# A change to a kernel

A Trainium2 kernel in Tile. Each change is traced through the code before it is run; then its result is given, and at the end why.

## The inputs

From the reference program:

~~~python
D_MODEL = 2048
BATCH = 1
SEQ = 512
DEPTH = 1
CHUNK = 64
D_MIX = D_MODEL
ATTN_WIDTH = D_MIX // 2
SSD_WIDTH = D_MIX - ATTN_WIDTH
ATTN_HEAD_DIM = 128
ATTN_Q_HEADS = ATTN_WIDTH // ATTN_HEAD_DIM
ATTN_KV_HEADS = 2
ROPE_THETA = 500000.0
ROPE_PARTIAL_DIV = 4
IDX_HEADS = 16
IDX_HEAD_DIM = 64
IDX_TOPK_MAX = 256
Q_BLOCK = 128
SSD_HEAD_DIM = 64
SSD_HEADS = SSD_WIDTH // SSD_HEAD_DIM
SSD_GROUPS = 4
SSD_HEADS_PER_GROUP = SSD_HEADS // SSD_GROUPS
SSD_STATE = 128
SSD_CONV = 4
SSD_CHUNK = CHUNK
SSD_XBC_WIDTH = SSD_WIDTH + 2 * SSD_GROUPS * SSD_STATE
DEEPNORM_ALPHA = (2.0 * DEPTH) ** 0.25
DEEPNORM_BETA = (8.0 * DEPTH) ** -0.25
LN_EPS = 1e-5
RMS_EPS = 1e-5
IN_WIDTHS = (
    ATTN_Q_HEADS * ATTN_HEAD_DIM,
    ATTN_KV_HEADS * ATTN_HEAD_DIM,
    ATTN_KV_HEADS * ATTN_HEAD_DIM,
    ATTN_WIDTH,
    IDX_HEADS * IDX_HEAD_DIM,
    IDX_HEAD_DIM,
    IDX_HEADS,
    SSD_WIDTH,
    SSD_XBC_WIDTH,
    SSD_HEADS,
)
IN_TOTAL = sum(IN_WIDTHS)
VALUE_COL = 2
def setup_inputs(seed=0):
    out = dict(first_inputs(seed))
    for name, value in second_inputs(seed + 1).items():
        if name != "x":
            out[name + "_2"] = value
    return out
def setup_inputs(seed=0):
    import zlib
    import numpy as np
    out = dict(_drawn_inputs(seed))
    spreads = {}
    factors = {'conv_b': 7.585,
     'ln_b': 3.834,
     'norm1_g_2': 5.291,
     'gm_norm_g_2': 8.0,
     'gm_bs_2': 4.269,
     'q_norm_g_2': 8.0,
     'k_norm_g_2': 8.0,
     'out_norm_g_2': 6.091,
     'norm2_g_2': 4.954,
     'b_group_2': 8.0,
     'b_route_2': 8.0}
    for name, (base, spread) in spreads.items():
        noise = np.random.default_rng([zlib.crc32(name.encode()), seed]).standard_normal(out[name].shape)
        drawn = base * np.exp(spread * noise) if base else spread * noise
        out[name] = __import__('jax').numpy.asarray(drawn.astype(out[name].dtype))
    for name, factor in factors.items():
        out[name] = (out[name] * factor).astype(out[name].dtype)
    return out
~~~

## The kernel

This version passes the check below. Parts that the changes do not touch are left out, as marked.

~~~python
import numpy as np
import concourse.bacc as bacc
import concourse.bass as bass
import concourse.bass_isa as bass_isa
import concourse.tile as tile
from concourse import mybir
from concourse.bass_utils import run_bass_kernel_spmd
F32 = mybir.dt.float32
F32R = mybir.dt.float32r
BF16 = mybir.dt.bfloat16
I32 = mybir.dt.int32
AF = mybir.ActivationFunctionType
OP = mybir.AluOpType
AX = mybir.AxisListType
PSUM = bass.MemoryType.PSUM
DRAM = bass.MemoryType.DRAM
S, D = 512, 2048
KT = 16
# ... lines 19 to 23 left out
class Kern:
# ... lines 25 to 29 left out
    def split(self, src, tag, shape=None, lo_eng=None, pool=None):
        nc, p = self.nc, pool or self.strm
        shape = shape or list(src.shape)
        hi = p.tile(shape, F32R, tag=tag + 'h', name=tag + 'h')
        lo = p.tile(shape, F32R, tag=tag + 'l', name=tag + 'l')
        self.split_into(hi, lo, src, lo_eng)
        return hi, lo
    def split_into(self, hi, lo, src, lo_eng=None):
        nc = self.nc
        nc.scalar.copy(hi, src)
        (lo_eng or nc.vector).tensor_tensor(lo, src, hi.bitcast(F32), OP.subtract)
    def wchunk(self, src, n=512):
        raw = self.strm.tile([128, 2, n], F32, tag='raw', name='raw', bufs=4)
        self.nc.sync.dma_start(raw, src)
        self.nlo = getattr(self, 'nlo', 0) + 1
        return self.split(raw, 'w', lo_eng=self.nc.gpsimd if self.nlo % 2 else None)
# ... lines 46 to 52 left out
    def sps(self):
        return self.pss.tile([128, 512], F32, tag='s', name='s')
    def t_part(self, ps, w, op, kc, first, last):
        for j, pj in enumerate(ps):
            for kk in range(2):
                c = slice(j * 128, j * 128 + 128)
                self.mm3(pj, (w[0][:, kk, c], w[1][:, kk, c]),
                         (op[kc][0][:, kk, :], op[kc][1][:, kk, :]),
                         first and kk == 0, last and kk == 1)
    def r_part(self, ps, w, op, kc, first, last, cols=slice(0, 512), toks=range(4)):
        for j in toks:
            for kk in range(2):
                t = slice(j * 128, j * 128 + 128)
# ... lines 66 to 77 stand in the diff
        y = self.small.tile([128, n], F32, tag='rs_y%d' % n, name='rs_y')
        t = self.small.tile([128, n], F32, tag='rs_t%d' % n, name='rs_t')
        yi = y.bitcast(I32)
        nc.vector.tensor_scalar(yi, m.bitcast(I32), 1, None, OP.logical_shift_right)
        nc.vector.tensor_scalar(yi, yi, -1, 0x5f3759df, OP.mult, OP.add)
        for _ in range(3):
            nc.vector.tensor_tensor(t, y, y, OP.mult)
            nc.vector.scalar_tensor_tensor(t, t, -0.5, m, OP.mult, OP.mult)
            nc.vector.scalar_tensor_tensor(y, t, 1.5, y, OP.add, OP.mult)
        return y
    def transposes(self, out, ins):
        for i, x in enumerate(ins):
            self.nc.tensor.transpose(out[:, i * 128:(i + 1) * 128], x, self.ident)
    def build(self):
        tc, nc, a = self.tc, self.nc, self.a
        with tc.tile_pool(name='const', bufs=1) as self.const, \
                tc.tile_pool(name='small', bufs=2) as self.small, \
                tc.tile_pool(name='strm', bufs=3) as self.strm, \
                tc.tile_pool(name='dram', bufs=1, space=DRAM) as self.dram, \
# ... lines 97 to 105 stand in the diff
                self.xr_cm = tc.tile_pool(name='xr', bufs=1, side='right', reuse_waits='tile')
                self.xr = self.xr_cm.__enter__()
                self.phase_b()
            if self.stop != 'x1':
                with tc.tile_pool(name='mx', bufs=1, reuse_waits='tile') as self.mx:
                    self.gather()
                    self.m0_cm.__exit__(None, None, None)
                    self.experts()
            self.xr_cm.__exit__(None, None, None)
    def constants(self):
        nc, a = self.nc, self.a
        self.cst = self.const.tile([128, a['cst'].shape[1]], F32, name='cst')
        nc.sync.dma_start(self.cst, a['cst'])
        self.ident = self.cst[:, 0:128]
        self.mask_le = self.cst[:, 128:256]
        self.mask_lt = self.cst[:, 256:384]
# ... lines 122 to 152 stand in the diff
        kw = dict(bufs=1, side='right', reuse_waits='tile')
        op = []
        ps_small = self.sps()
        ps0 = [self.gps() for _ in range(4)]
        for kc in range(8):
            raw = self.strm.tile([128, 2, 512], F32, tag='raw', name='raw', bufs=4)
            nc.sync.dma_start(raw, a['xT'][kc])
            o = self.op_tiles(kc)
            self.split_into(o[0], o[1], raw)
            op.append(o)
            w = self.wchunk(a['w_small'][kc], 128)
            self.t_part([ps_small], w, op, kc, kc == 0, kc == 7)
            w = self.wchunk(a['w_in'][0, kc])
            self.t_part(ps0, w, op, kc, kc == 0, kc == 7)
        self.opx = op
        vec = pa.tile([128, a['vec_a'].shape[1]], F32, name='vec_a')
        nc.sync.dma_start(vec, a['vec_a'])
        self.convw = vec[:, 0:80].rearrange('p (t k) -> p t k', k=5)
        self.normw = vec[:, 80:88]
        self.hv = pa.tile([16, 2], F32, name='hv')
        nc.sync.dma_start(self.hv, a['head_vec'])
# ... lines 174 to 180 stand in the diff
            nc.sync.dma_start(tabq, a['tab_q'])
            mask = [at.tile([128, 128 * (i + 1)], F32, name='mask%d' % i) for i in range(4)]
            nc.vector.memset(mask[0], 0.0)
            nc.vector.memset(mask[0][0:64, 64:128], NEG)
            kT = [at.tile([128, 512], F32, name='kT%d' % j) for j in range(2)]
            vh = at.tile([128, 4, 256], F32R, name='vh')
            vl = at.tile([128, 4, 256], F32R, name='vl')
            with tc.tile_pool(name='ix', **kw) as ix:
                self.small_block(ix, ps_small)
# ... lines 190 to 202 stand in the diff
                    for i in range(4):
                        self.attend(a2, g, i, qT, kT[g], vh, vl, mask[i], oT[g])
        z = []
        for b in range(2):
            ps = self.gemm('R', a['w_in'][5 + b], op)
# ... lines 208 to 230 stand in the diff
            for c in range(8):
                o = self.op_tiles(c)
                src = self.mixs[:, 2 * c:2 * c + 2, :] if c < 4 else oT[c // 2 - 2][:, (c % 2) * 2:(c % 2) * 2 + 2, :]
# ... lines 234 to 239 stand in the diff
        for kc in range(8):
            w = self.wchunk(self.a['w_in'][2, kc])
            self.t_part(ps[0:2], (w[0][:, :, 0:256], w[1][:, :, 0:256]), op, kc, kc == 0, kc == 7)
            for j in range(4):
                for kk in range(2):
                    t = slice(j * 128, j * 128 + 128)
                    o = ps[2 + j // 2][:, (j % 2) * 256:(j % 2) * 256 + 256]
                    self.mm3(o, (op[kc][0][:, kk, t], op[kc][1][:, kk, t]),
                             (w[0][:, kk, 256:512], w[1][:, kk, 256:512]),
                             kc == 0 and kk == 0 and j % 2 == 0, kc == 7 and kk == 1 and j % 2 == 1)
        for j in range(2):
            nc.scalar.copy(kT[j], ps[j])
# ... lines 252 to 261 left out
    def small_block(self, ix, ps):
        nc = self.nc
        self.kidx = ix.tile([64, 512], F32, name='kidx')
        nc.scalar.copy(self.kidx, ps[0:64])
        nc.scalar.copy(self.dt, ps[64:80])
        w = ix.tile([16, 512], F32, name='widx')
        nc.scalar.activation(w, ps[96:112], AF.Copy, scale=1.0 / 32.0)
        pt = self.sps()
        for i in range(4):
            nc.tensor.transpose(pt[:, i * 16:(i + 1) * 16], w[:, i * 128:(i + 1) * 128], self.ident[0:16, 0:16])
        self.wrow = self.pa.tile([128, 4, 16], F32, name='wrow')
        nc.scalar.copy(self.wrow, pt[:, 0:64].rearrange('p (i h) -> p i h', h=16))
    def dt_block(self, tmp):
        nc, pa, hv, dt = self.nc, self.pa, self.hv, self.dt
# ... lines 276 to 280 left out
        nc.scalar.activation(e, e, AF.Exp, scale=-1.0)
# ... lines 282 to 294 left out
        an = pa.tile([16, 1], F32, name='an')
# ... lines 296 to 305 left out
        self.ac_d = self.dram.tile([16, 512], F32, name='ac_d')
        nc.sync.dma_start(self.ac_d, ac)
        pt = self.sps()
# ... lines 309 to 311 left out
            nc.tensor.transpose(pt[:, 64 + i * 16:64 + (i + 1) * 16], ac[:, sl], self.ident[0:16, 0:16])
        self.dtr = pa.tile([128, 4, 16], F32, name='dtr')
        self.acr = pa.tile([128, 4, 16], F32, name='acr')
        nc.scalar.copy(self.dtr, pt[:, 0:64].rearrange('p (i h) -> p i h', h=16))
        nc.scalar.copy(self.acr, pt[:, 64:128].rearrange('p (i h) -> p i h', h=16))
        self.eac = pa.tile([128, 4, 16], F32, name='eac')
        nc.scalar.activation(self.eac, self.acr, AF.Exp)
        self.D('dtr', self.dtr)
        self.D('acr', self.acr)
    def conv_block(self, g, ps):
# ... lines 322 to 333 stand in the diff
                                               acc[:, d:], OP.mult, OP.add)
            nc.scalar.activation(u, acc, AF.Silu)
            out.append(u)
        return out
    def ssd_group(self, g, xbc, z):
        nc, p = self.nc, self.ssd
        hs = slice(g * 4, g * 4 + 4)
        bT, cT = xbc[2], xbc[3]
        xs = p.tile([128, 4, 256], F32, name='xs')
        for j in range(2):
            pt = self.sps()
            self.transposes(pt, [xbc[j][:, c * 128:(c + 1) * 128] for c in range(4)])
            nc.scalar.copy(xs[:, :, j * 128:(j + 1) * 128], pt.rearrange('p (c f) -> p c f', c=4))
        br = p.tile([128, 4, 128], F32, name='br')
        pt = self.sps()
        self.transposes(pt, [bT[:, c * 128:(c + 1) * 128] for c in range(4)])
        nc.scalar.copy(br, pt.rearrange('p (c f) -> p c f', c=4))
# ... lines 351 to 355 left out
        nc.vector.tensor_tensor(dec, alast, self.acr[:, :, hs], OP.subtract)
# ... lines 357 to 359 left out
        nc.vector.tensor_tensor(m, m, acs.to_broadcast([128, 4, 4, 128]), OP.subtract)
# ... lines 361 to 363 left out
        pc = self.sps()
        for c in range(4):
            sl = slice(c * 128, (c + 1) * 128)
            nc.tensor.matmul(pc[:, sl], lhsT=bT[:, sl], rhs=cT[:, sl], start=True, stop=True)
        nc.vector.tensor_tensor(cb, pc.rearrange('p (c l) -> p c l', c=4),
                                self.mask_le[:, None, :].to_broadcast([128, 4, 128]), OP.mult)
        for h in range(4):
            nc.vector.tensor_tensor(m[:, h], m[:, h], cb, OP.mult)
        x4 = xs.rearrange('p c (h d) -> p c h d', h=4)
        xdt = p.tile([128, 4, 4, 64], F32, name='xdt')
        nc.vector.tensor_tensor(xdt, x4, self.dtr[:, :, hs][:, :, :, None].to_broadcast([128, 4, 4, 64]), OP.mult)
# ... lines 375 to 381 stand in the diff
                c = cc * 2 + c2
                for h in range(4):
                    o = c2 * 256 + h * 64
                    nc.tensor.matmul(py[:, o:o + 64], lhsT=m[:, h, c, :], rhs=xdt[:, c, h, :], start=True, stop=True)
            nc.vector.tensor_tensor(y[:, cc * 2:cc * 2 + 2, :], py.rearrange('p (c f) -> p c f', c=2),
                                    xs[:, cc * 2:cc * 2 + 2, :], OP.add)
        hst = None
        for c in range(3):
            pst = self.sps()
            nc.tensor.matmul(pst[:, 0:256], lhsT=br[:, c, :], rhs=xdd[:, c].rearrange('p h d -> p (h d)'), start=True, stop=True)
            hn = p.tile([128, 4, 64], F32, tag='hst', name='hst', bufs=2)
            st = pst[:, 0:256].rearrange('p (h d) -> p h d', h=4)
            if hst is None:
                nc.scalar.copy(hn, st)
            else:
                nc.vector.tensor_tensor(hn, hst, cdec[:, c, :, None].to_broadcast([128, 4, 64]), OP.mult)
                nc.vector.tensor_tensor(hn, hn, st, OP.add)
            hst = hn
            nc.tensor.matmul(pst[:, 256:512], lhsT=cT[:, (c + 1) * 128:(c + 2) * 128], rhs=hst.rearrange('p h d -> p (h d)'),
                             start=True, stop=True)
            yo = p.tile([128, 4, 64], F32, tag='yo', name='yo', bufs=2)
            nc.vector.tensor_tensor(yo, pst[:, 256:512].rearrange('p (h d) -> p h d', h=4),
                                    self.eac[:, c + 1, hs][:, :, None].to_broadcast([128, 4, 64]), OP.mult)
            nc.vector.tensor_tensor(y[:, c + 1, :], y[:, c + 1, :], yo.rearrange('p h d -> p (h d)'), OP.add)
# ... lines 406 to 412 stand in the diff
        r = self.rsqrt(ss, 4)
        for c in range(4):
            nc.vector.tensor_scalar(y[:, c, :], y[:, c, :], r[:, c:c + 1], None, OP.mult)
        for j in range(2):
            pt = self.sps()
            self.transposes(pt, [y[:, c, j * 128:(j + 1) * 128] for c in range(4)])
            k = g * 2 + j
            nc.scalar.activation(self.mixs[:, k, :], pt, AF.Copy, scale=self.normw[:, k:k + 1])
    def op_tiles(self, c):
        return (self.op.tile([128, 2, 512], F32R, name='oph%d' % c, tag='oph%d' % c),
                self.op.tile([128, 2, 512], F32R, name='opl%d' % c, tag='opl%d' % c))
    def indexer(self, ix, score, ps):
# ... lines 425 to 431 left out
        for p in (0, 64):
            nc.scalar.copy(khh[p:p + 64], k)
            nc.vector.tensor_tensor(kll[p:p + 64], k, khh[0:64].bitcast(F32), OP.subtract)
        for b in range(2):
            if b == 1:
                ps = self.gemm('T', a['w_in'][1], op)
            for j in range(4):
                q = ix.tile([128, 512], F32, tag='qi', name='qi', bufs=4)
                nc.scalar.copy(q, ps[j])
                self.rope(q, tab, SHUF_I, 128, ix)
                for half in range(2):
# ... lines 443 to 445 left out
                    nc.scalar.copy(st[me], q[me])
                    nc.vector.tensor_tensor(st[ot], q[me], st[me].bitcast(F32), OP.subtract)
                    for i in (1, 2, 3):
                        n = 128 * (i + 1)
                        pl = self.sps()
# ... lines 451 to 461 left out
    def topk(self, at, score):
        nc = self.nc
        for i in (1, 2, 3):
            for _ in range(16):
# ... lines 466 to 471 left out
    def attend(self, a2, g, i, qT, kT, vh, vl, mask, oT):
# ... lines 473 to 475 left out
        ps = []
        for h in range(4):
            sp = self.sps()
# ... lines 479 to 487 left out
            ps.append(p)
        po = self.sps()
        for kb in range(i + 1):
            pt = self.sps()
            self.transposes(pt, [p[:, kb * 128:(kb + 1) * 128] for p in ps])
            t = self.split(pt, 'pT', pool=a2)
            d = slice(g * 128, g * 128 + 128)
            self.mm3(po, (vh[:, kb, d], vl[:, kb, d]), t, kb == 0, kb == i)
        nc.scalar.copy(oT[:, :, ts], po.rearrange('p (h f) -> p h f', h=4))
    def row_bcast(self, pool, src, n, name):
        t = pool.tile([128, n], F32, name=name)
        self.nc.sync.dma_start(t, src.broadcast_to([128, n]))
        return t
    def rows_to_op(self, x, ops, i):
        nc = self.nc
        for b in range(len(ops) // 2):
            pt = self.sps()
            self.transposes(pt, [x[:, (4 * b + j) * 128:(4 * b + j + 1) * 128] for j in range(4)])
            for u in range(2):
                src = pt[:, u * 256:(u + 1) * 256].rearrange('p (k t) -> p k t', k=2)
                o = ops[2 * b + u]
                ts = slice(i * 128, i * 128 + 128)
                self.split_into(o[0][:, :, ts], o[1][:, :, ts], src)
    def phase_b(self):
# ... lines 512 to 518 stand in the diff
            lnb = self.row_bcast(ln, a['ln_b'], 2048, 'lnb')
            g1 = self.row_bcast(ln, a['norm1_g'], 2048, 'g1')
            s1 = self.row_bcast(ln, self.mod[:, 2048:4096], 2048, 's1')
            nc.vector.scalar_tensor_tensor(g1, s1, 1.0, g1, OP.add, OP.mult)
# ... lines 523 to 530 stand in the diff
                    nc.vector.bn_stats(st[:, i, b, :], r[:, i, c])
            oph = [self.op_tiles(c) for c in range(8)]
            for i in range(4):
                mv = ln.tile([128, 2], F32, tag='mv', name='mv', bufs=2)
                nc.vector.bn_aggr(mv, st[:, i].rearrange('p b s -> p (b s)'))
                nc.vector.tensor_scalar(mv[:, 1:2], mv[:, 1:2], 1e-5, None, OP.add)
                rs = self.rsqrt(mv[:, 1:2], 1)
                t = ln.tile([128, 2048], F32, tag='t', name='t', bufs=2)
                nc.vector.scalar_tensor_tensor(t, r[:, i, :], mv[:, 0:1], lng, OP.subtract, OP.mult)
                nc.vector.scalar_tensor_tensor(r[:, i, :], t, rs, lnb, OP.mult, OP.add)
                ss = ln.tile([128, 1], F32, tag='ss', name='ss', bufs=2)
# ... lines 542 to 550 left out
        with tc.tile_pool(name='b2', **kw) as b2:
            self.mixer2(b2, oph)
        self.m0_cm = tc.tile_pool(name='m0', **kw)
        self.m0 = self.m0_cm.__enter__()
        self.route()
        self.D('x2', r)
    def head_norm(self, pool, x, g, out, scale=1.0 / 128, eps=1e-6):
        nc = self.nc
        ss = pool.tile([128, 4], F32, tag='hn_ss', name='hn_ss', bufs=2)
        jk = pool.tile([128, 128], F32, tag='hn_jk', name='hn_jk')
        for h in range(4):
            nc.scalar.activation(jk, x[:, h * 128:(h + 1) * 128], AF.Square, accum_out=ss[:, h:h + 1])
        nc.vector.tensor_scalar(ss, ss, scale, eps, OP.mult, OP.add)
        rs = self.rsqrt(ss, 4)
        for h in range(4):
            c = slice(h * 128, h * 128 + 128)
            nc.vector.scalar_tensor_tensor(out[:, c], x[:, c], rs[:, h:h + 1], g[h], OP.mult, OP.mult)
    def mixer2(self, b2, op):
        tc, nc, a, r = self.tc, self.nc, self.a, self.r
# ... lines 570 to 580 stand in the diff
        tri = b2.tile([128, 128], F32R, name='tri')
        nc.vector.tensor_scalar(one, self.ident, 0.0, 1.0, OP.mult, OP.add)
        nc.vector.tensor_scalar(tri, self.mask_lt, -1.0, 1.0, OP.mult, OP.add)
        neg = b2.tile([128, 128], F32, name='neg')
        nc.vector.tensor_scalar(neg, self.mask_lt, -NEG, NEG, OP.mult, OP.add)
        o = b2.tile([128, 4, 512], F32, name='o2')
        with tc.tile_pool(name='sb', **kw) as sb:
            qk = []
            for b, g in ((0, gq), (1, gk)):
                ps = self.gemm('R', a['w_in_2'][b], op)
                xT = sb.tile([128, 4, 512], F32, name='qkT%d' % b)
                for i in range(4):
                    t = b2.tile([128, 512], F32, tag='row', name='row', bufs=3)
                    self.head_norm(b2, ps[i], [g] * 4, t)
                    pt = self.sps()
                    self.transposes(pt, [t[:, h * 128:(h + 1) * 128] for h in range(4)])
                    nc.scalar.copy(xT[:, :, i * 128:(i + 1) * 128], pt.rearrange('p (h t) -> p h t', h=4))
                qk.append(xT)
            ps = self.gemm('R', a['w_in_2'][2], op)
            v = sb.tile([128, 4, 512], F32, name='v2')
            for i in range(4):
                nc.scalar.copy(v[:, i, :], ps[i])
            for h in range(4):
# ... lines 604 to 609 stand in the diff
                t = b2.tile([128, 512], F32, tag='row', name='row', bufs=3)
                vn = b2.tile([128, 512], F32, tag='row', name='vn', bufs=3)
                nc.scalar.activation(t, ps[i], AF.Gelu)
                self.head_norm(b2, t, [gm[:, h * 128:(h + 1) * 128] for h in range(4)], vn)
                pt = self.sps()
                for g in range(4):
                    c = slice(g * 128, g * 128 + 128)
                    nc.tensor.matmul(pt[:, c], lhsT=ws[:, g, :], rhs=vn[:, c], start=True, stop=True)
                for g in range(4):
                    c = slice(g * 128, g * 128 + 128)
                    nc.vector.tensor_scalar(sg[:, i, c], pt[:, c], bs[:, g:g + 1], None, OP.add)
            ps = self.gemm('R', a['w_in_2'][4], op)
            opy = [self.op_tiles(c) for c in range(4)]
            for i in range(4):
                t = b2.tile([128, 512], F32, tag='row', name='row', bufs=3)
                self.head_norm(b2, o[:, i, :], [go[:, 512 + h * 128:512 + (h + 1) * 128] for h in range(4)], t)
                self.rows_to_op(t, opy[0:2], i)
            for i in range(4):
                t = b2.tile([128, 512], F32, tag='row', name='row', bufs=3)
                vn = b2.tile([128, 512], F32, tag='row', name='vn', bufs=3)
                nc.scalar.activation(t, ps[i], AF.Gelu)
                nc.vector.tensor_tensor(t, t, sg[:, i, :], OP.mult)
                self.head_norm(b2, t, [go[:, h * 128:(h + 1) * 128] for h in range(4)], vn)
                self.rows_to_op(vn, opy[2:4], i)
# ... lines 634 to 641 stand in the diff
            z = b2.tile([128, n], F32, tag='z%d' % kb, name='z')
            e = b2.tile([128, 512], F32, tag='e', name='e', bufs=2)[:, 0:n]
            nc.vector.tensor_scalar(z, pz[:, 0:n], SCALE, None, OP.mult)
            nc.scalar.activation(e, z, AF.Abs)
            nc.scalar.activation(e, e, AF.Exp, scale=-1.0)
# ... lines 647 to 671 stand in the diff
                nc.tensor.matmul(po[:, i * 128:(i + 1) * 128], lhsT=zs[kb][:, (i - kb) * 128:(i - kb + 1) * 128],
                                 rhs=v[:, kb, h * 128:(h + 1) * 128], start=kb == 0, stop=kb == i)
        nc.scalar.copy(o[:, :, h * 128:(h + 1) * 128], po.rearrange('p (i d) -> p i d', i=4))
    def route(self):
        nc, a, r, m0 = self.nc, self.a, self.r, self.m0
        gate = self.row_bcast(m0, self.mod[:, 4096:6144], 2048, 'gate1')
        col = m0.tile([128, 3, KT], F32, name='col')
        nc.sync.dma_start(col[:, 0, :], a['norm2_g'].rearrange('o (k p) -> p (o k)', p=128))
        nc.sync.dma_start(col[:, 1, :], self.mod[:, 8192:10240].rearrange('o (k p) -> p (o k)', p=128))
        nc.sync.dma_start(col[:, 2, :], self.mod[:, 6144:8192].rearrange('o (k p) -> p (o k)', p=128))
        nc.vector.scalar_tensor_tensor(col[:, 0, :], col[:, 1, :], 1.0, col[:, 0, :], OP.add, OP.mult)
        wr = m0.tile([128, KT, 36], F32, name='wr')
        nc.sync.dma_start(wr, a['w_route'])
        ws = m0.tile([128, KT, 36], F32, name='wrs')
        nc.vector.tensor_tensor(ws, wr, col[:, 0, :, None].to_broadcast([128, KT, 36]), OP.mult)
        br = m0.tile([1, 36], F32, name='br2')
        nc.sync.dma_start(br, a['b_route'])
        pc = self.sps()
        for k in range(KT):
            nc.tensor.matmul(pc[0:1, 0:36], lhsT=col[:, 2, k:k + 1], rhs=wr[:, k, :], start=k == 0, stop=k == KT - 1)
# ... lines 692 to 694 left out
        gs = self.row_bcast(m0, a['norm2_g'], 2048, 'g2')
        sh = self.row_bcast(m0, self.mod[:, 8192:10240], 2048, 's2')
        nc.vector.scalar_tensor_tensor(gs, sh, 1.0, gs, OP.add, OP.mult)
        nc.sync.dma_start(sh, self.mod[:, 6144:8192].broadcast_to([128, 2048]))
        lg = self.sps()
        ss = m0.tile([128, 4, 4], F32, name='ss2')
        for b in range(4):
            ps = self.gemm('R', a['w_out_2'][b], self.opy, nk=4)
            for i in range(4):
# ... lines 704 to 708 left out
                pt = self.sps()
                self.transposes(pt, [r[:, i, b * 512 + j * 128:b * 512 + (j + 1) * 128] for j in range(4)])
                xt = m0.tile([128, 512], F32, tag='xt', name='xt', bufs=2)
                nc.scalar.copy(xt, pt)
                for j in range(4):
                    k = b * 4 + j
                    nc.tensor.matmul(lg[:, i * 36:(i + 1) * 36], lhsT=xt[:, j * 128:(j + 1) * 128], rhs=ws[:, k, :],
                                     start=k == 0 and i == 0, stop=k == KT - 1 and i == 3)
# ... lines 717 to 724 left out
        self.h2 = self.dram.tile([512, 2048], F32, name='h2')
# ... lines 726 to 730 left out
        def new(name, n, dt=F32):
            return m0.tile([128, 4, n], dt, name=name)
        def bc(x, n):
            return x.to_broadcast([128, 4, n])
        iota = self.iota32[:, None, :].to_broadcast([128, 4, 32])
        iota_p = self.iota32p[:, None, :].to_broadcast([128, 4, 32])
        def first_max(x, n, oh, v, tag):
            e = new('e' + tag, n)
            ix = new('ix' + tag, 1)
# ... lines 740 to 745 left out
        G, gv, gd, pg = new('G', 4), new('gv', 1), new('gd', 4), new('pg', 1)
        first_max(gl, 4, G, gv, 'g')
        nc.vector.tensor_tensor(gd, gl, bc(gv, 4), OP.subtract)
# ... lines 749 to 751 left out
        el = new('el', 32)
        nc.vector.tensor_scalar(G, G, 1.0e30, NEG, OP.mult, OP.add)
        nc.vector.tensor_tensor(el.rearrange('p i (g e) -> p i g e', g=4), L[:, :, 4:36].rearrange('p i (g e) -> p i g e', g=4),
                                G[:, :, :, None].to_broadcast([128, 4, 4, 8]), OP.add)
        O1, O2, v1, v2 = new('O1', 32), new('O2', 32), new('v1', 1), new('v2', 1)
# ... lines 757 to 761 left out
        nc.vector.tensor_tensor(v2, v2, v1, OP.subtract)
# ... lines 763 to 767 left out
        mb = new('mb', 32, BF16)
# ... lines 769 to 773 left out
        pr = self.sps()
# ... lines 775 to 777 left out
        T = new('T', 32)
# ... lines 779 to 784 left out
        one = m0.tile([128, 32], F32, name='one32')
        nc.vector.memset(one, 1.0)
        st = m0.tile([128, 32], F32, name='start')
        nc.vector.tensor_tensor_scan(st, one, cnt, 0.0, OP.mult, OP.add)
        nc.vector.tensor_tensor(st, st, cnt, OP.subtract)
        pos = new('pos', 32)
        nc.vector.tensor_tensor(pos, pr[:, 0:128].rearrange('p (i e) -> p i e', i=4), off[:, 0:4, :], OP.add)
        nc.vector.tensor_tensor(pos, pos, st[:, None, :].to_broadcast([128, 4, 32]), OP.add)
# ... lines 793 to 804 left out
        self.tok = self.dram.tile([1024, 1], I32, name='tok')
# ... lines 806 to 810 left out
    def overflow_table(self, st, cnt):
        nc, m0 = self.nc, self.m0
        P = 8
# ... lines 814 to 816 left out
        one = m0.tile([P, 32], F32, name='nbone')
        v = m0.tile([P, 8], F32, name='nbv')
        nc.vector.memset(one, 1.0)
# ... lines 820 to 822 left out
        nc.vector.tensor_tensor_scan(t, one, nb, 0.0, OP.mult, OP.add)
# ... lines 824 to 827 left out
        nc.vector.tensor_tensor(v[:, 1:2], self.tokid[0:P, 0:1], v[:, 1:2], OP.subtract)
# ... lines 829 to 835 left out
        nc.vector.tensor_tensor(v[:, 3:4], v[:, 3:4], v[:, 1:2], OP.subtract)
# ... lines 837 to 842 left out
        self.ovf = self.dram.tile([P, 8], I32, name='ovf')
# ... lines 844 to 846 left out
    def gather(self):
        nc, m0 = self.nc, self.m0
        self.xg = self.mx.tile([128, KT, 1152], F32, name='xg')
# ... lines 850 to 852 left out
        for s in range(8):
# ... lines 854 to 856 left out
            for b in range(4):
                pt = self.sps()
# ... lines 859 to 863 left out
                else:
                    nc.scalar.copy(dst, src)
    def reg(self, ap, engines, hi):
        return self.nc.values_load(ap, engines=engines, min_val=0, max_val=hi,
# ... lines 868 to 872 left out
    def expert(self, ex, e, start, cnt=None, rows=None):
        nc, a = self.nc, self.a
        win = []
        for c in range(4):
            hi = ex.tile([128, 4, 128], F32R, tag='xh%d' % c, name='xh')
            lo = ex.tile([128, 4, 128], F32R, tag='xl%d' % c, name='xl')
            src = self.xg[:, 4 * c:4 * c + 4, bass.ds(start, 128)]
            nc.scalar.copy(hi, src)
            nc.vector.tensor_tensor(lo, src, hi.bitcast(F32), OP.subtract)
            win.append((hi, lo))
        pg = self.sps()
        for c in range(8):
            w = self.wchunk(self.pick(a['w_gu'], e, c))
            for kk in range(2):
                k = 2 * c + kk
                hi, lo = win[k // 4]
                self.mm3(pg, (hi[:, k % 4, :], lo[:, k % 4, :]), (w[0][:, kk, :], w[1][:, kk, :]), k == 0, k == KT - 1)
        h = ex.tile([128, 256], F32, tag='h', name='h', bufs=2)
        nc.scalar.activation(h, pg[:, 0:256], AF.Silu)
        nc.vector.tensor_tensor(h, h, pg[:, 256:512], OP.mult)
        pt = self.sps()
# ... lines 894 to 902 left out
        if rows is not None:
# ... lines 904 to 908 left out
    def experts(self):
        tc, nc, a, r = self.tc, self.nc, self.a, self.r
        kw = dict(bufs=1, side='right', reuse_waits='tile')
        E = mybir.EngineType
        self.ys = self.dram.tile([1152, 2048], F32, name='ys')
        with tc.tile_pool(name='ex', **kw) as ex:
            self.gate2 = self.row_bcast(ex, self.mod[:, 10240:12288], 2048, 'gate2')
# ... lines 916 to 937 left out
            for i in range(4):
                y = []
                for k in range(2):
# ... lines 941 to 943 left out
                    y.append(t)
# ... lines 945 to 948 left out
def _np(x):
    return np.asarray(x)
def _pack(w, n=512):
    K, N = w.shape
    return np.ascontiguousarray(w.reshape(K // 256, 2, 128, N // n, n).transpose(3, 0, 2, 1, 4))
def prep(i):
    f = np.float32
    o = {}
    x = _np(i['x'])[0]
    o['x'] = x.reshape(4, 128, 2048)
    o['xT'] = np.ascontiguousarray(x.reshape(512, 8, 2, 128).transpose(1, 3, 2, 0))
    st = np.cumsum((0,) + IN_W)
    w = _np(i['w_in'])[0]
    q, k, v, za, qi, ki, wi, zs, xbc, dt = [w[:, st[j]:st[j + 1]] for j in range(10)]
    sm = np.zeros((2048, 128), f)
# ... lines 964 to 967 left out
    cw, cb = _np(i['conv_w'])[0], _np(i['conv_b'])[0]
    c5 = np.concatenate([cw, cb[None]], 0)
    gx = [np.r_[g * 256:(g + 1) * 256, 1024 + g * 128:1024 + (g + 1) * 128, 1536 + g * 128:1536 + (g + 1) * 128]
          for g in range(4)]
    blocks = [qi[:, :512], qi[:, 512:], np.concatenate([k, v], 1), q[:, :512], q[:, 512:], zs[:, :512], zs[:, 512:]]
    blocks += [xbc[:, s] for s in gx] + [za[:, :512], za[:, 512:]]
    o['w_in'] = np.stack([_pack(b)[0] for b in blocks])
    gxa = np.concatenate(gx)
    va = np.zeros((128, 88), f)
    va[:, 0:80] = c5[:, gxa].reshape(5, 16, 128).transpose(2, 1, 0).reshape(128, 80)
    va[:, 80:88] = _np(i['ssd_norm_w'])[0].reshape(8, 128).T
    o['vec_a'] = va
    o['head_vec'] = np.ascontiguousarray(np.stack([_np(i['dt_bias'])[0], _np(i['a_log'])[0]], 1))
    o['d_skip'] = _np(i['d_skip'])
    p = np.arange(128)
    i32 = np.tile(np.arange(32)[None], (128, 1))
    o['cst'] = np.concatenate([np.eye(128), p[:, None] <= p[None], p[:, None] < p[None], i32, i32 + 64,
                               p[:, None] + 128 * np.arange(4)[None]], 1).astype(f)
    def table(dim, rows):
        rot = dim // 4
        half = rot // 2
        inv = (np.float32(500000.0) ** (-np.arange(half, dtype=f) * f(2.0) / f(rot))).astype(f)
        ang = (np.arange(512, dtype=f)[None] * inv[:, None]).astype(f).astype(np.float64)
        c, s = np.ones((dim, 512)), np.zeros((dim, 512))
        c[:half] = c[half:rot] = np.cos(ang)
        s[:half], s[half:rot] = -np.sin(ang), np.sin(ang)
        reps = -(-rows // dim)
        return np.stack([np.tile(c, (reps, 1))[:rows], np.tile(s, (reps, 1))[:rows]], 1).astype(f)
# ... lines 996 to 1003 stand in the diff
                 ('k_norm_g', 'k_norm_g_2'), ('out_norm_g', 'out_norm_g_2'), ('gm_norm_g', 'gm_norm_g_2')):
        o[n] = _np(i[m])
    w2 = _np(i['w_in_2'])[0]
    o['w_in_2'] = np.concatenate([_pack(w2[:, s:s + 512]) for s in (1024, 1536, 2048, 512, 0)], 0)
    wo = _np(i['w_out_2'])[0]
    o['w_out_2'] = _pack(np.concatenate([wo[512:], wo[:512]], 0))
    o['gm_ws'] = np.ascontiguousarray(_np(i['gm_ws_2'])[0].transpose(2, 0, 1))
    o['norm2_g'] = _np(i['norm2_g_2'])
    wr = np.concatenate([_np(i['w_group_2'])[0], _np(i['w_route_2'])[0]], 1)
    o['w_route'] = np.ascontiguousarray(wr.reshape(16, 128, 36).transpose(1, 0, 2))
    o['b_route'] = np.concatenate([_np(i['b_group_2']), _np(i['b_route_2'])], 1)
    gu = np.stack([_np(i['w_gate_2'])[0], _np(i['w_up_2'])[0]], 2)
    o['w_gu'] = np.ascontiguousarray(gu.reshape(32, 8, 2, 128, 512).transpose(0, 1, 3, 2, 4))
    o['w_dn'] = np.ascontiguousarray(_np(i['w_down_2'])[0].reshape(32, 2, 128, 4, 512).transpose(0, 3, 2, 1, 4))
    o['gm_bs'] = np.ascontiguousarray(_np(i['gm_bs_2'])[0].T)
    return o
def kernel(**inputs):
    arrays = prep(inputs)
    nc = bacc.Bacc("TRN2", target_bir_lowering=False, num_devices=1)
    aps = {n: nc.dram_tensor("in_" + n, v.shape, mybir.dt.from_np(v.dtype), kind="ExternalInput").ap()
           for n, v in arrays.items()}
    aps['out'] = nc.dram_tensor("out", (4, 128, D), F32, kind="ExternalOutput").ap()
# ... lines 1026 to 1029 left out
    return np.asarray(r.results[0]["out"]).reshape(1, S, D)
~~~

## The check

Each version is built for the chip and then run in the instruction-level simulator with its race detector on. The run must end, and the outputs must be finite and agree with the reference within bounds. A version can fail by a data race, a semaphore race, a deadlock, NaN or inf, wrong values, a read of memory that it has not written, or a refusal by the build. The simulator fills memory that was never written with NaN and refuses most reads of bytes that still belong to an earlier tile. Tile gives a tile its slot at its first write; tiles of one tag take their slots in the order in which the code first writes them, while other ready work may be reordered; a deadlock over slots is found when the kernel is built.

## Change 1, to the kernel above

~~~diff
--- before.py
+++ after.py
@@ -66,12 +66,13 @@
                 self.mm3(ps[j], (op[kc][0][:, kk, t], op[kc][1][:, kk, t]),
                          (w[0][:, kk, cols], w[1][:, kk, cols]),
                          first and kk == 0, last and kk == 1)
-    def gemm(self, kind, wsrc, op, nk=8):
+    def gemm(self, kind, wsrc, op, nk=8, bg=2):
         ps = [self.gps() for _ in range(4)]
         part = self.t_part if kind == 'T' else self.r_part
         for kc in range(nk):
             w = self.wchunk(wsrc[kc])
             part(ps, w, op, kc, kc == 0, kc == nk - 1)
+            self.bg(bg)
         return ps
     def rsqrt(self, m, n):
         nc = self.nc
@@ -97,9 +98,9 @@
                 tc.tile_pool(name='psg', bufs=4, space=PSUM) as self.psg, \
                 tc.tile_pool(name='pss', bufs=4, space=PSUM) as self.pss:
             self.constants()
-            with tc.tile_pool(name='op', bufs=1) as self.op:
-                with tc.tile_pool(name='modp', bufs=1, side='right', reuse_waits='tile') as self.modp, \
-                        tc.tile_pool(name='pa', bufs=1, side='right', reuse_waits='tile') as self.pa:
+            with tc.tile_pool(name='modp', bufs=1) as self.modp, tc.tile_pool(name='op', bufs=1) as self.op:
+                self.bg_steps = self.modulation()
+                with tc.tile_pool(name='pa', bufs=1, side='right', reuse_waits='tile') as self.pa:
                     self.phase_a()
                 if self.stop in ('ssd', 'attn'):
                     return
@@ -122,31 +123,28 @@
         self.iota32 = self.cst[:, 384:416]
         self.iota32p = self.cst[:, 416:448]
         self.tokid = self.cst[:, 448:452]
-    def mod_segment(self, s, pool=False):
-        with self.tc.high_priority(offset=-400):
-            self._mod_segment(s, pool)
-    def _mod_segment(self, s, pool):
+    def modulation(self):
         nc, p = self.nc, self.modp
-        if s == 0:
-            c = self.const.tile([128, KT], F32, name='c_in')
-            nc.sync.dma_start(c, self.a['c'])
-            self.c_silu = self.const.tile([128, KT], F32, name='c_silu')
-            nc.scalar.activation(self.c_silu, c, AF.Silu)
-            self.mod = self.dram.tile([1, 12 * 1024], F32, name='mod')
-        acc = p.tile([128, 1024], F32, tag='macc', name='macc')
-        nc.gpsimd.memset(acc, 0.0)
-        nc.sync.dma_start(acc[0:2], self.a['mod_add'][s])
-        for k in range(KT):
-            w = self.strm.tile([128, 1024], F32, tag='raw', name='wm', bufs=4)
-            nc.sync.dma_start(w, self.a['w_mod'][s, k])
-            ck = self.c_silu[:, k:k + 1]
-            if pool:
-                nc.scalar.activation(w, w, AF.Copy, scale=ck)
-                nc.gpsimd.tensor_tensor(acc, acc, w, OP.add)
-            else:
-                nc.vector.scalar_tensor_tensor(acc, w, ck, acc, OP.mult, OP.add)
-        nc.gpsimd.partition_all_reduce(acc, acc, 128, bass_isa.ReduceOp.add)
-        nc.sync.dma_start(self.mod[:, s * 1024:(s + 1) * 1024], acc[0:1])
+        c = self.const.tile([128, KT], F32, name='c_in')
+        nc.sync.dma_start(c, self.a['c'])
+        c_silu = self.const.tile([128, KT], F32, name='c_silu')
+        nc.scalar.activation(c_silu, c, AF.Silu)
+        self.mod = self.dram.tile([1, 12 * 1024], F32, name='mod')
+        for s in range(24):
+            acc = p.tile([128, 512], F32, tag='macc', name='macc')
+            nc.gpsimd.memset(acc, 0.0)
+            nc.sync.dma_start(acc[0:2], self.a['mod_add'][s])
+            for k in range(KT):
+                w = p.tile([128, 512], F32, tag='wm', name='wm', bufs=2)
+                nc.sync.dma_start(w, self.a['w_mod'][s, k])
+                nc.vector.scalar_tensor_tensor(acc, w, c_silu[:, k:k + 1], acc, OP.mult, OP.add)
+                if k == KT - 1:
+                    nc.gpsimd.partition_all_reduce(acc, acc, 128, bass_isa.ReduceOp.add)
+                    nc.sync.dma_start(self.mod[:, s * 512:(s + 1) * 512], acc[0:1])
+                yield
+    def bg(self, n):
+        for _ in range(n):
+            next(self.bg_steps, None)
     def phase_a(self):
         tc, nc, a = self.tc, self.nc, self.a
         pa = self.pa
@@ -174,7 +172,6 @@
         self.dskip = pa.tile([128, 16], F32, name='dskip')
         nc.sync.dma_start(self.dskip, a['d_skip'].broadcast_to([128, 16]))
         qT = [pa.tile([128, 512], F32, tag='q%d' % h, name='qT') for h in range(8)]
-        oT = [pa.tile([128, 4, 512], F32, name='oT%d' % g) for g in range(2)]
         self.dt = pa.tile([16, 512], F32, name='dt')
         with tc.tile_pool(name='at', **kw) as at:
             tabq = at.tile([32, 2, 512], F32, name='tab_q')
@@ -190,13 +187,15 @@
                 self.indexer(ix, mask, ps0)
                 self.kv_block(ix, tabq, kT, vh, vl)
                 self.topk(at, mask)
+            ol_cm = tc.tile_pool(name='ol', bufs=1, reuse_waits='tile')
+            ol = ol_cm.__enter__()
+            oT = [ol.tile([128, 4, 512], F32, name='oT%d' % g) for g in range(2)]
             with tc.tile_pool(name='a2', **kw) as a2:
                 for g in range(2):
                     ps = self.gemm('T', a['w_in'][3 + g], op)
                     for j in range(4):
                         nc.scalar.copy(qT[4 * g + j], ps[j])
                         self.rope(qT[4 * g + j], tabq, SHUF_Q, 32, a2)
-                    self.mod_segment(g, True)
                     if g == 0:
                         with tc.tile_pool(name='tmp', **kw) as tmp:
                             self.dt_block(tmp)
@@ -208,23 +207,18 @@
             z.append([pa.tile([128, 512], F32, tag='q%d' % (4 * b + j), name='z') for j in range(4)])
             for j in range(4):
                 nc.scalar.activation(z[b][j], ps[j], AF.Silu)
-            self.mod_segment(2 + b, False)
         with tc.tile_pool(name='ssd', **kw) as self.ssd:
             self.mixs = self.ssd.tile([128, 8, 512], F32, name='mixs')
             for g in range(4):
                 xs = self.conv_block(g, self.gemm('T', a['w_in'][7 + g], op))
-                if g:
-                    self.mod_segment(3 + g, g == 2)
                 self.ssd_group(g, xs, [z[g // 2][j][:, (g % 2) * 256:(g % 2) * 256 + 256] for j in range(4)])
             self.D('mixs', self.mixs)
             for g in range(2):
                 ps = self.gemm('T', a['w_in'][11 + g], op)
                 for j in range(4):
-                    zt = self.ssd.tile([128, 512], F32, tag='cacc', name='zt', bufs=2)
+                    zt = self.ssd.tile([128, 512], F32, tag='cacc', name='zt')
                     nc.scalar.activation(zt, ps[j], AF.Silu)
                     nc.vector.tensor_tensor(oT[g][:, j, :], oT[g][:, j, :], zt, OP.mult)
-                if g == 0:
-                    self.mod_segment(7, False)
             self.D('oT0', oT[0])
             self.D('oT1', oT[1])
             newop = []
@@ -234,6 +228,7 @@
                 self.split_into(o[0], o[1], src)
                 newop.append(o)
             self.opm = newop
+        ol_cm.__exit__(None, None, None)
     def kv_block(self, ix, tabq, kT, vh, vl):
         nc, op = self.nc, self.opx
         ps = [self.gps() for _ in range(4)]
@@ -322,12 +317,12 @@
         nc = self.nc
         us, out = [], []
         for j in range(4):
-            u = self.ssd.tile([128, 512], F32, tag='cu%d' % j, name='cu')
+            u = self.ssd.tile([128, 512], F32, tag='cu%d' % j, name='cu', bufs=1 + j // 2)
             nc.scalar.copy(u, ps[j])
             us.append(u)
         for j in range(4):
             t, u = g * 4 + j, us[j]
-            acc = self.ssd.tile([128, 512], F32, tag='cacc', name='cacc', bufs=2)
+            acc = self.ssd.tile([128, 512], F32, tag='cacc', name='cacc')
             nc.scalar.activation(acc, u, AF.Identity, scale=self.convw[:, t, 3:4], bias=self.convw[:, t, 4:5])
             for d in (1, 2, 3):
                 nc.vector.scalar_tensor_tensor(acc[:, d:], u[:, :512 - d], self.convw[:, t, 3 - d:4 - d],
@@ -375,7 +370,7 @@
         xdd = p.tile([128, 4, 4, 64], F32, name='xdd')
         nc.gpsimd.tensor_tensor(xdd, xdt, dec[:, :, :, None].to_broadcast([128, 4, 4, 64]), OP.mult)
         nc.gpsimd.tensor_tensor(x4, x4, self.dskip[:, None, hs][:, :, :, None].to_broadcast([128, 4, 4, 64]), OP.mult)
-        y = p.tile([128, 4, 256], F32, name='y')
+        y = xs
         for cc in range(2):
             py = self.sps()
             for c2 in range(2):
@@ -406,7 +401,7 @@
         ss = p.tile([128, 4], F32, name='ss')
         for c in range(4):
             nc.gpsimd.tensor_tensor(y[:, c, :], y[:, c, :], z[c], OP.mult)
-        sq = p.tile([128, 256], F32, name='sq')
+        sq = p.tile([128, 256], F32, tag='yo', name='sq', bufs=2)
         for c in range(4):
             nc.scalar.activation(sq, y[:, c, :], AF.Square, accum_out=ss[:, c:c + 1])
         nc.vector.tensor_scalar(ss, ss, 1.0 / 256, 1e-5, OP.mult, OP.add)
@@ -512,7 +507,7 @@
         tc, nc, a = self.tc, self.nc, self.a
         kw = dict(bufs=1, side='right', reuse_waits='tile')
         r = self.r = self.xr.tile([128, 4, 2048], F32, name='r')
-        with tc.tile_pool(name='modp2', **kw) as self.modp, tc.tile_pool(name='ln', **kw) as ln:
+        with tc.tile_pool(name='ln', **kw) as ln:
             for i in range(4):
                 nc.sync.dma_start(r[:, i, :], a['x'][i])
             lng = self.row_bcast(ln, a['ln_g'], 2048, 'lng')
@@ -523,8 +518,7 @@
             nc.sync.dma_start(s1, self.mod[:, 0:2048].broadcast_to([128, 2048]))
             st = ln.tile([128, 4, 4, 6], F32, name='st')
             for b in range(4):
-                ps = self.gemm('R', a['w_out'][b], self.opm)
-                self.mod_segment(8 + b, b == 1)
+                ps = self.gemm('R', a['w_out'][b], self.opm, bg=3)
                 for i in range(4):
                     c = slice(b * 512, b * 512 + 512)
                     nc.vector.scalar_tensor_tensor(r[:, i, c], r[:, i, c], ALPHA, ps[i], OP.mult, OP.add)
@@ -570,11 +564,6 @@
         kw = dict(bufs=1, side='right', reuse_waits='tile')
         gq = self.row_bcast(b2, a['q_norm_g'], 128, 'gq')
         gk = self.row_bcast(b2, a['k_norm_g'], 128, 'gk')
-        go = self.row_bcast(b2, a['out_norm_g'], 1024, 'go')
-        gm = self.row_bcast(b2, a['gm_norm_g'], 512, 'gm')
-        ws = b2.tile([128, 4, 128], F32, name='ws')
-        nc.sync.dma_start(ws, a['gm_ws'])
-        nc.vector.tensor_tensor(ws, ws, self.mask_le[:, None, :].to_broadcast([128, 4, 128]), OP.mult)
         bs = b2.tile([128, 4], F32, name='bs')
         nc.sync.dma_start(bs, a['gm_bs'])
         one = b2.tile([128, 128], F32R, name='one')
@@ -604,6 +593,11 @@
                 self.stick(sb, h, qk[0][:, h, :], qk[1][:, h, :], v, o, one, tri, neg)
         self.D('o2', o)
         with tc.tile_pool(name='b3', **kw) as b3:
+            go = self.row_bcast(b3, a['out_norm_g'], 1024, 'go')
+            gm = self.row_bcast(b3, a['gm_norm_g'], 512, 'gm')
+            ws = b3.tile([128, 4, 128], F32, name='ws')
+            nc.sync.dma_start(ws, a['gm_ws'])
+            nc.vector.tensor_tensor(ws, ws, self.mask_le[:, None, :].to_broadcast([128, 4, 128]), OP.mult)
             sg = b3.tile([128, 4, 512], F32, name='sg')
             ps = self.gemm('R', a['w_in_2'][3], op)
             for i in range(4):
@@ -634,8 +628,9 @@
         self.opy = opy
     def stick(self, b2, h, qT, kT, v, o, one, tri, neg):
         nc = self.nc
-        zs, sph, spl = [], [], []
-        for kb in range(4):
+        zs = [None] * 4
+        later = None
+        for kb in (3, 2, 1, 0):
             n = 512 - kb * 128
             pz = self.sps()
             nc.tensor.matmul(pz[:, 0:n], lhsT=kT[:, kb * 128:(kb + 1) * 128], rhs=qT[:, kb * 128:], start=True, stop=True)
@@ -647,25 +642,27 @@
             nc.scalar.activation(e, e, AF.Ln, bias=1.0)
             nc.vector.scalar_tensor_tensor(e, z, 0.0, e, OP.max, OP.add)
             nc.vector.tensor_tensor(e[:, 0:128], e[:, 0:128], self.mask_lt, OP.mult)
-            hi = b2.tile([128, n], F32R, tag='sph%d' % kb, name='sph')
-            lo = b2.tile([128, n], F32R, tag='spl%d' % kb, name='spl')
+            hi = b2.tile([128, 512], F32R, tag='sph', name='sph', bufs=2)[:, 0:n]
+            lo = b2.tile([128, 512], F32R, tag='spl', name='spl', bufs=2)[:, 0:n]
             self.split_into(hi, lo, e)
-            zs.append(z)
-            sph.append(hi)
-            spl.append(lo)
-        for kb in range(4):
-            n = 512 - kb * 128
             pS = self.sps()
-            nc.tensor.matmul(pS[:, 0:n], lhsT=tri, rhs=sph[kb], start=True, stop=False)
-            nc.tensor.matmul(pS[:, 0:n], lhsT=tri, rhs=spl[kb], start=False, stop=kb == 3)
-            for k2 in range(kb + 1, 4):
-                d = (k2 - kb) * 128
-                nc.tensor.matmul(pS[:, d:n], lhsT=one, rhs=sph[k2], start=False, stop=False)
-                nc.tensor.matmul(pS[:, d:n], lhsT=one, rhs=spl[k2], start=False, stop=k2 == 3)
-            z = zs[kb]
+            nc.tensor.matmul(pS[:, 0:n], lhsT=tri, rhs=hi, start=True, stop=False)
+            nc.tensor.matmul(pS[:, 0:n], lhsT=tri, rhs=lo, start=False, stop=True)
             nc.vector.tensor_tensor(z, z, pS[:, 0:n], OP.subtract)
+            if later is not None:
+                nc.vector.tensor_tensor(z[:, 128:], z[:, 128:], later[:, 0:n - 128], OP.subtract)
+            if kb:
+                pO = self.sps()
+                nc.tensor.matmul(pO[:, 0:n], lhsT=one, rhs=hi, start=True, stop=False)
+                nc.tensor.matmul(pO[:, 0:n], lhsT=one, rhs=lo, start=False, stop=True)
+                new = b2.tile([128, 384], F32, tag='later', name='later', bufs=2)
+                nc.scalar.copy(new[:, 0:n], pO[:, 0:n])
+                if later is not None:
+                    nc.vector.tensor_tensor(new[:, 128:n], new[:, 128:n], later[:, 0:n - 128], OP.add)
+                later = new
             nc.vector.tensor_tensor(z[:, 0:128], z[:, 0:128], neg, OP.add)
             nc.scalar.activation(z, z, AF.Exp)
+            zs[kb] = z
         po = self.sps()
         for i in range(4):
             for kb in range(i + 1):
@@ -996,8 +993,8 @@
     o['tab_i'] = table(64, 128)
     o['tab_q'] = table(128, 32)
     o['c'] = np.ascontiguousarray(_np(i['c_2']).reshape(16, 128).T)
-    o['w_mod'] = np.ascontiguousarray(_np(i['w_mod_2']).reshape(16, 128, 12, 1024).transpose(2, 0, 1, 3))
-    o['mod_add'] = np.ascontiguousarray(np.stack([_np(i['b_mod_2']), _np(i['mod_layer_2'])[0]]).reshape(2, 12, 1024).transpose(1, 0, 2))
+    o['w_mod'] = np.ascontiguousarray(_np(i['w_mod_2']).reshape(16, 128, 24, 512).transpose(2, 0, 1, 3))
+    o['mod_add'] = np.ascontiguousarray(np.stack([_np(i['b_mod_2']), _np(i['mod_layer_2'])[0]]).reshape(2, 24, 512).transpose(1, 0, 2))
     wo = _np(i['w_out'])[0]
     o['w_out'] = _pack(np.concatenate([wo[1024:], wo[:1024]], 0))
     for n, m in (('ln_g', 'ln_g'), ('ln_b', 'ln_b'), ('norm1_g', 'norm1_g_2'), ('q_norm_g', 'q_norm_g_2'),
~~~

### Trace

**Step 1. The diff, in order.**
- `gemm` gains `bg=2` and calls `self.bg(bg)` after each weight chunk.
- Pools: `modp` moves from the right side to the left, under `op`, and stays open through `phase_b`.
- `modulation` is a generator with 24 segments of 512 columns. Its tags `macc` and `wm` (bufs=2) live in `modp`.
- `phase_a`: `oT` moves from `pa` to a new left pool `ol`; the `mod_segment` calls go; `zt` and `cacc` get one buffer.
- `conv_block`: `cu2` and `cu3` get two buffers.
- `ssd_group`: `y = xs`; `sq` shares the tag `yo`.
- `phase_b`: `modp2` goes, and the `w_out` gemms use `bg=3`.
- `mixer2`: `go`, `gm` and `ws` move into `b3`.
- `stick`: one loop over kb = 3..0 with a running sum `later`.
- `prep`: `w_mod` and `mod_add` are repacked in 24 by 512.

**Step 2. Are the `mod` columns written before each read?**
The generator yields 24·16 = 384 times. The sixteenth step of a segment emits the reduce and the DMA before its `yield`. Gemms in `phase_a`: indexer 1, attention 2, z 2, xbc 4, za 2, which is 11·8·2 = 176 steps, so segments 0..10 or columns 0..5631. The first block and `kv_block` use own loops and add none. `phase_b` first reads `mod[:, 2048:4096]` and `0:2048`, which are covered. The `w_out` gemms add 4·8·3 = 96, giving 272. `mixer2` adds 5·16 = 80, giving 352, or 22 segments and columns 0..11263. `route` reads 4096:6144, 8192:10240 and 6144:8192, all below 11264. Its four gemms with nk=4 add 4·4·2 = 32, giving exactly 384. `experts` reads 10240:12288 afterwards, when segment 23 has been emitted. The `next` that reaches step 384 runs the final DMA, and no step falls after `modp` closes.

**Step 3. Generator contents.**
`self.mod` and the two `const` tiles are created at the first `next`, in the indexer gemm, long before `phase_b`. For s=0, k=0: memset of `acc`, DMA of `mod_add[0]` (shape [2,512]) into rows 0:2, DMA of `w`, then the multiply-add. `w_mod` as (24,16,128,512) puts row k·128+p at partition p, which matches `c` reshaped and transposed. At k=2, `wm` needs the slot of k=0, freed by that step's multiply-add. At s=1 `macc` waits for the output DMA of s=0, which waits for nothing in s=1. These chains take no PSUM slot and no `strm` slot, so a gemm holding four banks cannot close a cycle with them. Operands are SBUF fp32 on both the Vector and GpSimd engines, and Tile tracks the DRAM tile `mod`.

**Step 4. Pool nesting.**
Can `ol`, opened inside `with ... 'at'`, close after `at`? `ol` is on the left over `op`, while `at`, `a2`, `ssd` and `pa` are on the right. The untouched code closes `m0` (right) inside `mx` (left), with `op` already closed while `m0` is open, so the sides nest separately. On the left, `ol` closes before `op`. `ol` may cover bytes that `ix` used; it has `reuse_waits='tile'`. The later `xr`, `ln` and `mx` have it too.

**Step 5. SSD aliasing.**
`xdt` reads `x4` before the in-place product with `dskip`, so a write-after-read edge orders them. Then `y[:, cc*2:...] = py + xs[...]` reads and writes the same elements. For c=0 the state term goes to `y[:, 1, :]`, for c=2 to `y[:, 3, :]`. No later line needs the old `xs`. The Square writes `sq`, [128,256] fp32, 1024 bytes like `yo`; with two slots it waits for the second `yo`, whose add precedes it. `cu0` of the next group waits only for this group's transposes. The single `cacc` is released by its Silu before the next j writes it; `zt` is released by its product.

**Step 6. `stick`, by hand.**
- kb=3: n=128, `later` is None, z minus pS, and `new[:, 0:128]` receives one·sp3.
- kb=2: n=256. `z[:, 128:]` is 128 wide and loses `later[:, 0:128]`. The old code applied one·sph[3] at d=128, the same columns. `new[:, 0:256]` gets one·sp2, then `new[:, 128:256] += later[:, 0:128]`.
- kb=1: n=384. `z[:, 128:]` is 256 wide and matches; `new` fills all 384 columns. Its slot was kb=3's, whose readers came in kb=2.
- kb=0: n=512, `z[:, 128:]` is 384 wide, all of it written in kb=1; no `pO` is made.

Each `pS` and `pO` group is now two matmuls, `start=True` then `stop=True`, in its own bank. The Trainium skill's PSUM page says that the first matmul clears a bank's bits; pz, pS and pO are separate tiles, so no open group is disturbed. Each Vector instruction has at most one PSUM input. `sph` with two slots suffices, as both matmul pairs read `hi` and `lo` in the same trip. `zs[kb]` is set for all four before `po`. The split subtraction moves rounding by a few fp32 ulps only.

**Step 7. `b3` tiles.**
`go`, `gm` and `ws` are used only inside `with ... 'b3'`; the `sb` part uses `gq`, `gk`, `one`, `tri` and `neg`. `ws` is loaded and masked there before its matmul.

**Step 8. Space in `b2` with `sb`, in bytes per partition.**
Left: const about 1936, small about 256, strm 16384+24576, modp 6144, op 65536, total 114832. Right: xr 32768 for `r`; b2 about 17504; sb 16384+8192+5120+4096+8192+3072 = 45056. The sum of these terms is 210160. SBUF has 224 KiB less the 16 KiB descriptor scratch, as the skill's SBUF page gives it: about 208 KiB. The version before comes, by the same terms, to 108688+32768+25696+44032 = 211184, so the peak falls by 1024.

**Step 9. Space elsewhere.**
SSD: left +6144, right modp −4096, `cu` +4096, `cacc` −2048, `y` −4096, `sq` −1024, net −1024. In `ln` the growth is 2048 on a printed total near 197300. In `a2` it is also 2048, but the tiles of `attend`, `rope` and `dt_block` are partly left out, so that total cannot be formed; printed parts leave about 39 KiB for them. `route` grows by 6144 with roughly 65000 free before `m0`.

**Step 10. Forecast.**
No certain fault appears. The riskiest new access is the set of reads of `mod` against a generator paced by gemms; it closes in `route`, where `nk=4` brings the count to 384 before `experts` reads the last columns. The remaining doubt is space in `a2` with `tmp`. The version is expected to pass.

Verdict before the run: it passes the check (chance of passing: 86 in 100).

### Result

The version passed the check.

## Why change 1 passed

A near version produced NaN or inf:

~~~text
NonfiniteError: mod_764 has 131072 nan elements, 50%
~~~

From that version to this one:

~~~diff
--- before.py
+++ after.py
@@ -519,5 +519,5 @@
             st = ln.tile([128, 4, 4, 6], F32, name='st')
             for b in range(4):
-                ps = self.gemm('R', a['w_out'][b], self.opm)
+                ps = self.gemm('R', a['w_out'][b], self.opm, bg=3)
                 for i in range(4):
                     c = slice(b * 512, b * 512 + 512)
~~~

The place most easily broken is the coverage of `self.mod`. The background generator must be advanced 24·16 = 384 times before `experts` reads `self.mod[:, 10240:12288]`. Only `gemm` advances it in the printed code: 11·8·2 = 176 steps in `phase_a`, 4·8·3 = 96 with `bg=3` in `phase_b`, 5·8·2 = 80 in `mixer2` and 4·4·2 = 32 in `route`. The sum is exactly 384, with no step to spare, so the sixteenth step of segment 23 issues the last store.

The near version lacks `bg=3`. Its `w_out` gemms give 4·8·2 = 64 steps, and the total is 352, or 22 segments. Columns 0..11263 are written and 11264..12287 are not. Its `route` reads still hold: 320 steps have run before them, which is 20 segments or columns 0..10239, and the highest column read there is 10239. The broadcast into `gate2` then reads 128·2048 = 262144 elements, of which 128·1024 = 131072 were never written. That is the message's 50% of `mod_764`, and no earlier `mod` read falls short.

The deciding rules are the code's own step count and the checker's NaN fill of unwritten memory.

On a chip. No chip run of this version is shown, and a pass in the simulator leaves that open.

The trace in hindsight. Step 2 decided it: it counted "4·8·3 = 96" for the `w_out` gemms and reached 384 before the read of 10240:12288. Step 10 picked the same access as the riskiest but credited `nk=4` for closing it; `bg=3` supplies the 32 steps that the near version misses. The recounted sums of the listed terms, 210160 against 211184 bytes, agree. Step 9 left the `a2` total open because tiles of `attend`, `rope` and `dt_block` are left out; the build's acceptance settles that doubt for space. Step 6's "few fp32 ulps" was an estimate; the run shows only that the result stays within bounds.

To carry over. When work moves into a generator paced by other loops, multiply out the steps consumed before each read of its output, the last one above all, and compare them with the steps that the covering segments need.
